# A change to a kernel

A Trainium2 kernel in raw Bass. Each change is traced through the code before it is run; then its result is given, and at the end why.

## The inputs

From the reference program:

~~~python
D_MODEL = 1024
BATCH = 1
SEQ = 128
DEPTH = 2
DEC_BATCH = 1
DEC_SEQ = 256
PAST_LEN = 128
GRID_W = 64
HEAD_DIM = 64
ATTN_HEADS = 8
ATTN_KV_HEADS = 2
ATTN_GROUP = ATTN_HEADS // ATTN_KV_HEADS
DIFF_HEADS = 4
DIFF_QK_DIM = 2 * HEAD_DIM
DIFF_V_DIM = 2 * HEAD_DIM
RWKV_HEADS = 8
RWKV_HEAD_DIM = 64
BRANCH_WIDTH = 512
W_LORA = 64
A_LORA = 64
G_LORA = 128
D_FF = 2816
Q_BLOCK = 128
N_BRANCH = 3
N_MOD = 9
ROPE_THETA = 10000.0
ROPE_AXIS_DIM = HEAD_DIM // 2
DEEPNORM_ALPHA = (2.0 * DEPTH) ** 0.25
DEEPNORM_BETA = (8.0 * DEPTH) ** -0.25
LN_EPS = 1e-5
RMS_EPS = 1e-6
RWKV_GN_EPS = 64e-5
A_Q_W = ATTN_HEADS * HEAD_DIM
A_KV_W = ATTN_KV_HEADS * HEAD_DIM
B_QK_W = DIFF_HEADS * DIFF_QK_DIM
B_V_W = DIFF_HEADS * DIFF_V_DIM
C_IN_W = 3 * BRANCH_WIDTH + 2 * W_LORA + 2 * A_LORA + G_LORA
IN_SPLITS = (N_BRANCH * D_MODEL, A_Q_W, A_KV_W, A_KV_W, B_QK_W, B_QK_W, B_V_W, C_IN_W)
IN_WIDTH = sum(IN_SPLITS)
kernel_name = 'hybrid_flow_prefix_trunk'
~~~

The reference program's inputs, by name, type and shape:

~~~text
x_prompt: float32 [1, 128, 1024]
x_sample: float32 [1, 256, 1024]
cache_attn_k: float32 [1, 2, 2, 128, 64]
cache_attn_v: float32 [1, 2, 2, 128, 64]
cache_diff_k: float32 [1, 2, 4, 128, 128]
cache_diff_v: float32 [1, 2, 4, 128, 128]
state_rwkv: float32 [1, 2, 2, 8, 64, 64]
c: float32 [1, 1024]
c_ctx: float32 [1024]
w_mod: float32 [2, 1024, 9216]
b_mod: float32 [2, 9216]
ln_g: float32 [2, 3, 1024]
ln_b: float32 [2, 3, 1024]
ffn_w_in: float32 [2, 2, 1024, 5632]
ffn_w_out: float32 [2, 2, 2816, 1024]
w_in: float32 [2, 1024, 7296]
qk_norm_g: float32 [2, 2, 64]
diff_lambda: float32 [2, 4, 64]
diff_subln_g: float32 [2, 128]
rwkv_mu: float32 [2, 1920]
rwkv_w0: float32 [2, 2, 512]
rwkv_w2: float32 [2, 2, 64, 512]
rwkv_a0: float32 [2, 2, 512]
rwkv_a2: float32 [2, 2, 64, 512]
rwkv_g2: float32 [2, 128, 512]
rwkv_k_k: float32 [2, 512]
rwkv_k_a: float32 [2, 512]
rwkv_r_k: float32 [2, 8, 64]
rwkv_gn_g: float32 [2, 512]
rwkv_gn_b: float32 [2, 512]
w_up: float32 [2, 3, 512, 1024]
w_out: float32 [2, 1024, 1024]
~~~

## The kernel

This version passes the check below. Parts that the changes do not touch are left out, as marked.

~~~python
import math
from contextlib import ExitStack
import numpy as np
import concourse.bass as bass
from concourse import mybir
ALU = mybir.AluOpType
ACT = mybir.ActivationFunctionType
AX_X = mybir.AxisListType.X
F32 = mybir.dt.float32
F32R = mybir.dt.float32r
D = 1024
KD = D // 128
# ... lines 13 to 16 left out
NCH = TOK // 128
PAST = 128
HD = 64
# ... lines 20 to 25 left out
NB = BW // 128
# ... lines 27 to 30 left out
GN_EPS = 64e-5
KAPPA = math.exp(-0.5)
SCALE = HD ** -0.5
# ... lines 34 to 39 left out
LEVELS = (1, 2, 4, 8, 16, 32)
NL = len(LEVELS) - 1
# ... lines 42 to 64 left out
def shape_constants():
# ... lines 66 to 69 left out
    c[:, CO_BLK:CO_BLK + 128] = (i[:, None] // HD == i[None] // HD)
    for m in range(128):
        first = m % 32 < 16
        c[m + 16 if first else m - 16, CO_ROT + m] = -1.0 if first else 1.0
        c[(m + HD) % 128, CO_SWAP + m] = 1.0
# ... lines 75 to 77 left out
    for p in range(128):
        axis, f = (p % HD) // 32, p % 16
# ... lines 80 to 102 left out
def plan_fillers():
    b0 = NB * NCH
# ... lines 105 to 173 left out
def plan_attention():
    units, set_turn, turn_unit = [], {}, []
    for tile in range(2 * NB):
        for c in range(NCH):
            n, u = len(set_turn), len(units)
            turns = [len(turn_unit) + i for i in range(2 if tile < NB else 1)]
            units.append({"c": c, "tile": tile, "u": u, "first": c == 0, "last": c == NCH - 1,
# ... lines 181 to 195 left out
    after = [first + -(-inner * (i + 1) // steps) for i in range(steps)]
# ... lines 197 to 199 left out
def build(nc, I, O):
# ... lines 201 to 208 left out
    def over(ap, n):
        return ap.rearrange("p (o w) -> p o w", o=1).to_broadcast([128, n, ap.shape[1]])
    glob = ExitStack()
    with glob:
        def sb(name, shape, dt=F32, ctx=glob):
            return ctx.enter_context(nc.sbuf_tensor(name, shape, dt))
        def sem(name):
            sems.append(glob.enter_context(nc.semaphore(name)))
            return sems[-1]
# ... lines 218 to 251 left out
        eps, half = lam[:, 8:12], lam[:, 12:12 + 2 * NQ].rearrange("p (d q) -> p d q", d=2)
# ... lines 253 to 272 left out
        with ExitStack() as ph:
            xrows = sb("xrows", [128, NCH, D], ctx=ph)
        with ExitStack() as mix:
            cmix = sb("cmix", [128, C_BLOCKS, TOK], ctx=mix)
            merged = sb("merged", [128, KD, TOK], ctx=mix)
            with ExitStack() as ph:
# ... lines 279 to 296 left out
                t1 = sb("t1", [128, TOK], ctx=ph)
                t2 = sb("t2", [128, TOK], ctx=ph)
                t3 = sb("t3", [128, TOK], ctx=ph)
                st = sb("st", [128, 4, 4], ctx=ph)
                rq = sb("rq", [128, 5, NCH, 2], ctx=ph)
                rsub = sb("rsub", [128, NCH], ctx=ph)
            with ExitStack() as ph:
                sb("gate2_kept", [128, KD, TOK], ctx=ph)
                lora_w = sb("lora_w", [128, BW], ctx=ph)
                lora_a = sb("lora_a", [128, BW], ctx=ph)
                lora_g = sb("lora_g", [128, BW], ctx=ph)
                vtok = sb("vtok", [128, NB, NQ, CH], ctx=ph)
                with ExitStack() as same:
                    out_lo = sb("out_lo", [128, KD, TOK], F32R, same)
                ar = sb("ar", [128, 2, 2, NQ, 2, CH], ctx=ph)
                btok = sb("btok", [128, 2 * NQ, CH], ctx=ph)
                ktok = sb("ktok", [128, 2 * NQ, CH], ctx=ph)
                xt = sb("xt", [128, 2 * NQ, CH], ctx=ph)
                xi = sb("xi", [128, 2 * NQ, CH], ctx=ph)
                ltm = sb("ltm", [128, 2 * NQ, CH], ctx=ph)
                guc = sb("guc", [128, 2, TOK], ctx=ph)
                tl = sb("tl", [128, 2 * NQ, CH], ctx=ph)
                kk = sb("kk", [128, TOK], ctx=ph)
                osum = sb("osum", [128, TOK], ctx=ph)
                ksum = sb("ksum", [128, 2, TOK], ctx=ph)
                sg = sb("sg", [128, 2, TOK], ctx=ph)
                aa = sb("aa", [128, 2, TOK], ctx=ph)
                cs = sb("cs", [128, 2, TOK], ctx=ph)
                zi = sb("zi", [128, 2, TOK], ctx=ph)
# ... lines 326 to 331 stand in the diff
                ksq = (guc[:, 0, :], guc[:, 1, :], tl[:, 0:NQ, :].rearrange("p q s -> p (q s)"),
                       tl[:, NQ:2 * NQ, :].rearrange("p q s -> p (q s)"))
                rn = ln_st[:, :].rearrange("p (c h) -> p c h", c=NCH)
        out_hi = xm_lo
        brc_hi, brc_lo = xm_hi[:, 0:NB, :], xm_hi[:, NB:2 * NB, :]
        grs, xts, btoks, ktoks = (gr2, gr), (xt2, xt), (btok2, btok), (ktok2, ktok)
        acc = [glob.enter_context(nc.psum_tensor(f"acc{i}", [128, 512], F32)) for i in range(ACC)]
        pb = [glob.enter_context(nc.psum_tensor(f"pb{i}", [128, 512], F32)) for i in range(4)]
        raw_in = [sem(f"raw_in{i}") for i in range(RAW)]
        hi_done, lo_done, chunk_used = sem("hi_done"), sem("lo_done"), sem("chunk_used")
        acc_free = [sem(f"acc_free{i}") for i in range(ACC)]
        mod_in = [sem(f"mod_in{i}") for i in range(MODR)]
        modx_in = [sem(f"modx_in{i}") for i in range(MODR)]
        mod_done = sem("mod_done")
        mod_row, mod_t = sem("mod_row"), sem("mod_t")
        dch, ach, pch = sem("dve_chain"), sem("act_chain"), sem("pool_chain")
        par_in, par_t, par_done = sem("par_in"), sem("par_t"), sem("par_done")
        xf_ready, xhi_ready, xm_ready, scaled = sem("xf_ready"), sem("xhi_ready"), sem("xm_ready"), sem("scaled")
        cond_ready, hhi_done, h_ready = sem("cond_ready"), sem("hhi_done"), sem("h_ready")
        d_ready, sq_ready, sq_used = (sem(n) for n in ("d_ready", "sq_ready", "sq_used"))
        tile_sum, tok_sums, stat_ready, spread_t = (sem(n) for n in ("tile_sum", "tok_sums", "stat_ready", "spread_t"))
        var_ready, std_done, n_ready, x_ready = (sem(n) for n in ("var_ready", "std_done", "n_ready", "x_ready"))
        lam_in, lam_b, lam_dot, lam_exp, lam_done = (sem(n) for n in ("lam_in", "lam_b", "lam_dot", "lam_exp", "lam_done"))
        pads, cin_ready, csum_ready, cmix_ready = (sem(n) for n in ("pads", "cin_ready", "csum_ready", "cmix_ready"))
        qsq_ready, qn_ready = sem("qsq_ready"), sem("qn_ready")
        rms_sums, rms_std, rms_inv, rms_spread = (sem(n) for n in ("rms_sums", "rms_std", "rms_inv", "rms_spread"))
        rot_done, rope_ready, swap_done, swap_ready = (sem(n) for n in ("rot_done", "rope_ready", "swap_done", "swap_ready"))
        cache_in, kt_done, kc_ready = (sem(n) for n in ("cache_in", "kt_done", "kc_ready"))
        vt_done, kout_t, kout_ready, kv_out = (sem(n) for n in ("vt_done", "kout_t", "kout_ready", "kv_out"))
        scored, max_done, exp_done, probs_ready = (sem(n) for n in ("scored", "max_done", "exp_done", "probs_ready"))
        probs_t, probs_t_ready, weighted_done = (sem(n) for n in ("probs_t", "probs_t_ready", "weighted_done"))
        tile_read, branch_hi, branch_ready = (sem(n) for n in ("tile_read", "branch_hi", "branch_ready"))
        sub_sq, sub_done = sem("sub_sq"), sem("sub_done")
        sig_done, gated, merged_done, merged_hi = (sem(n) for n in ("sig_done", "gated", "merged_done", "merged_hi"))
        lora_in, lora_act, vtok_t, vtok_ready = (sem(n) for n in ("lora_in", "lora_act", "vtok_t", "vtok_ready"))
        kk_sq, kk_ms, kk_std, rn_ready, rn_t, kk_ready = (
            sem(n) for n in ("kk_sq", "kk_ms", "kk_std", "rn_ready", "rn_t", "kk_ready"))
        lora_decay, decay_done, lora_rate, rate_done, sg_ready = (
            sem(n) for n in ("lora_decay", "decay_done", "lora_rate", "rate_done", "sg_ready"))
        z_ready, exps_done, key_raw, key_ready, ab_ready = (
            sem(n) for n in ("z_ready", "exps_done", "key_raw", "key_ready", "ab_ready"))
        tok_t, tok_ready, gram_done, gram_read = (sem(n) for n in ("tok_t", "tok_ready", "gram_done", "gram_read"))
        lt_ready = sem("lt_ready")
        ltm_ready, xt0_ready, xt_ready, xi_t, xi_ready = (
            sem(n) for n in ("ltm_ready", "xt0_ready", "xt_ready", "xi_t", "xi_ready"))
        tl_done, tl_ready, u_done, ut_done = (sem(n) for n in ("tl_done", "tl_ready", "u_done", "ut_done"))
        state_in, state_t, sp_ready = (sem(n) for n in ("state_in", "state_t", "sp_ready"))
# ... lines 379 to 386 stand in the diff
        init_in, x_in, init_t, init_done, y_t, y_done, y_rest, y_out = (
            sem(n) for n in ("init_in", "x_in", "init_t", "init_done", "y_t", "y_done", "y_rest", "y_out"))
        def linker(eng, chain):
            count = {}
            def done(ins, s):
                count[s.name] = count.get(s.name, 0) + 1
                ins.then_inc(s, 1)
                eng.wait_ge(s, count[s.name])
            def link(ins):
                done(ins, chain)
            def freed(ins, key):
                ins.then_inc(free_sem(key), 1)
                wait_freed(eng, key)
            return link, done, freed
        def early_bank(m):
            return pb[(m + 2) % 4]
        def lx_bank(n, d):
            return pb[d + 2 * (1 - n % 2)]
        def u_bank(n, d):
            return pb[d + 2 * (n % 2)]
        def gbank(key):
            if key == ("w", 0) or key == ("w", 1):
                return early_bank(key[1])
            return acc[group_no[key] % ACC]
        def wait_group(eng, key):
            eng.wait_ge(chunk_used, group_end[key] + 1)
# ... lines 413 to 427 left out
        def pre_rows(sy, v):
            rows = [(pst[0:72, 0, :], v("b_mod").rearrange("l (k p) -> (l k) p", p=128)),
# ... lines 430 to 440 left out
                    (pst[52:54, 1, 0:HD], v("qk_norm_g").rearrange("l s d -> (l s) d")),
                    (pst[52:54, 1, HD:128], v("qk_norm_g").rearrange("l s d -> (l s) d"))]
# ... lines 443 to 514 left out
        with nc.Block() as block:
# ... lines 516 to 529 left out
            def _(pe):
# ... lines 531 to 536 left out
                for k in range(KD):
                    if k >= 4:
                        pe.wait_ge(init_done, k - 2)
                    for c in range(NCH):
# ... lines 541 to 550 left out
            def _(dve):
                link, done, freed = linker(dve, dch)
                for i, e in enumerate((LN_EPS, RMS_EPS, GN_EPS, 1e-12)):
                    dve.memset(eps[:, i:i + 1], e)
# ... lines 555 to 574 left out
        with nc.Fori(0, DEPTH, hint_back_edge=True) as l:
# ... lines 576 to 603 left out
            with nc.Block() as block:
                @block.sync
                def _(sy):
# ... lines 607 to 699 left out
                    sy.wait_ge(y_done, NCH)
                    sy.wait_ge(y_rest, NCH)
# ... lines 702 to 705 left out
                def _(pe):
# ... lines 707 to 748 left out
                    def turn_values(n):
                        wait_freed(pe, V_KEYS[n])
                        open_group(("vt", n))
                        for c in range(NCH):
# ... lines 753 to 764 left out
                    def token_sums(col, of, first):
                        for c in range(NCH):
# ... lines 767 to 769 left out
                    def spread(bank, of):
                        for c in range(NCH):
                            mm = pe.matmul(bank[:, c * 128:(c + 1) * 128], of[:, c:c + 1].to_broadcast([128, 128]), ident,
# ... lines 773 to 862 left out
                    def head_sums(i):
                        pe.wait_ge(qsq_ready, i + 1)
                        for c in range(NCH):
# ... lines 866 to 888 left out
                    def expand(bank, by, col):
                        for c in range(NCH):
                            for hh in range(2):
                                mm = pe.matmul(bank[HALVES[hh], c * 128:(c + 1) * 128],
                                               by[:, c, col + hh:col + hh + 1].to_broadcast([128, CH]), ident, start=True, stop=True)
# ... lines 894 to 923 left out
                    def scores(un):
# ... lines 925 to 927 left out
                        for n, e in un["sets"]:
                            if n >= 2:
                                pe.wait_ge(exp_done, n - 1)
                            p = slice(HD * e, HD * e + HD)
# ... lines 932 to 954 left out
                    def weigh(un):
# ... lines 956 to 964 left out
                        for k in range(nk):
                            tok = 0 if c == 0 else k + 1
                            if tile < NB:
                                kv = 2 * tile // 4
                                for e in range(2):
                                    mm = pe.matmul(pb[3][HALVES[e], c * 128:(c + 1) * 128], va[:, tok, HD * kv:HD * kv + HD],
# ... lines 971 to 994 left out
                    for u, un in enumerate(units):
# ... lines 996 to 1000 left out
                        second = units[u - 1] if 1 <= u <= NB * NCH else None
# ... lines 1002 to 1021 left out
                    def key_sums():
                        for j in range(NB):
                            pe.wait_ge(kk_sq, j + 1)
                            for c in range(NCH):
# ... lines 1026 to 1033 left out
                    def prepare_decay(j, d):
                        if j == 0:
                            bank = pb[d]
                        else:
                            bank = (acc[3], pb[1])[d]
                            if d == 1 and j >= 2:
                                pe.wait_ge(xt_ready, 2 * (NL + 1) * (j - 1))
# ... lines 1041 to 1050 left out
                    def gram(j, p):
# ... lines 1052 to 1060 left out
                        else:
                            pe.wait_ge(xt_ready, 2 * (NL + 1) * j - 3 + p)
# ... lines 1063 to 1088 left out
                    def lx_ready(j, n, d):
                        pe.wait_ge(ltm_ready, 2 * NL * j + 2 * (n - 1) + d + 1)
                        pe.wait_ge(xi_ready, 2 * NL * j + 2 * (n - 1) + d + 1)
                    def u_ready(j, n, d):
                        pe.wait_ge(tl_ready, 2 * NL * j + 2 * (n - 1) + d + 1)
                        pe.wait_ge(xt_ready, 2 * (NL + 1) * j + 2 * (n - 1) + d + 1)
# ... lines 1095 to 1102 left out
                    def ut_quads(j, n, d, q):
                        out, cross = lx_bank(n, d)[:, q * CH:(q + 1) * CH], n == NL and d == 1
# ... lines 1105 to 1118 left out
                    def level_u0_lx1(j, n):
                        u_ready(j, n, 0)
                        lx_ready(j, n, 1)
                        for q in range(NQ):
                            uu = u_quads(j, n, 0, q) if n < NL else ut_quads(j, n, 0, q)
                            lx = lx_quads(n, 1, q)
                        uu.then_inc(u_done if n < NL else ut_done, 1)
                        lx.then_inc(tl_done, 1)
                    def level_ut(j, n, d):
                        if n == NL:
# ... lines 1129 to 1144 left out
                    def scan_right(j, i):
# ... lines 1146 to 1162 left out
                        if i == 0 and j >= 1:
                            pe.wait_ge(gn_moved, 2 * j)
# ... lines 1165 to 1168 left out
                    def scan_solve(j, i):
                        pe.wait_ge(r_ready, NSTEP * j + i + 1)
                        if i == 0:
                            pe.wait_ge(xt_ready, 2 * (NL + 1) * (j + 1))
                        for s, d, q in scan_chains(i):
                            mm = quads(slot(acc[0], 4 + s), xts[j % 2][:, NQ * d + q, :], rs[:, s, :], True, True)
                        mm.then_inc(sa_done, 1)
                    def scan_update(j, i):
                        chains = scan_chains(i)
                        pe.wait_ge(sas_ready, NSTEP * j + i + 1)
                        if i < NSTEP - 1:
                            for s, d, q in chains:
                                mm = quads(slot(acc[1], s), btoks[j % 2][:, NQ * d + q, :], sas[:, s, :], False, True)
                            mm.then_inc(sn_done, 1)
                            right_new(j, i + 1)
                        for s, d, q in chains:
                            mm = quads(slot(acc[2], q), sas[:, s, :], grs[j % 2][:, NQ * d + q, 0, :], False, i == NSTEP - 1)
                        if i == NSTEP - 1:
                            mm.then_inc(o_done, 1)
                    def turn_new(j):
                        pe.wait_ge(spo_ready, j + 1)
                        if j + 1 < NB:
                            pe.wait_ge(tok_ready, 4 * (j + 2))
                        else:
                            pe.wait_ge(out_done, j)
                        for d in range(2):
                            mm = quads(slot(acc[3], d), spo[:, d, :], id64, True, True)
                        mm.then_inc(spo_t, 1)
                    def tile_sums(j):
                        pe.wait_ge(o_read, j + 1)
                        pe.matmul(acc[2][:, 0:TOK], blk, osum[:, :], start=True, stop=True).then_inc(gn_mean, 1)
                        pe.wait_ge(bonus_in, j + 1)
# ... lines 1201 to 1207 stand in the diff
                    def tile_root(j):
                        pe.wait_ge(gnr_ready, j + 1)
                        expand(acc[2], gnr, 0).then_inc(gnr_t, 1)
                    def tile_gate(j):
                        pe.wait_ge(bonus_read, j + 1)
                        pe.matmul(acc[3][:, 0:TOK], lora_g[:, j * 128:(j + 1) * 128], cmix[:, 14, :], start=True, stop=True
                                  ).then_inc(out_gate, 1)
                    tail = [unit[0] for unit in fillers[len(units):]]
                    turn(units[-1])
                    filler(tail[0], None)
                    weigh(units[-1])
                    pe.wait_ge(lora_in, 48)
                    pe.wait_ge(lora_act, 2)
                    pe.wait_ge(exp_done, len(set_turn))
                    prepare_decay(0, 0)
                    prepare_decay(0, 1)
                    key_sums()
                    filler(tail[1], None)
                    sub_sums(units[-1])
                    prepare_rate(0, 0)
                    prepare_rate(0, 1)
                    filler(tail[2], None)
                    pe.wait_ge(kk_std, 1)
                    sub_spread_out(units[-1])
                    pe.wait_ge(rms_std, 1 + NB)
                    prepare_norm(0)
# ... lines 1234 to 1243 left out
                    for j in range(NB):
# ... lines 1245 to 1297 left out
                        for n in range(2, NL + 1):
# ... lines 1299 to 1307 left out
                            if n == NL:
                                start_states(j)
                            level_u0_lx1(j, n)
                            if old and n == NL:
                                tile_gate(s)
                                tile_root(s)
                            level_ut(j, n, 0 if n < NL else 1)
# ... lines 1315 to 1332 left out
                    tile_root(NB - 1)
# ... lines 1334 to 1349 left out
                    for n in range(2 * NCH):
# ... lines 1351 to 1357 left out
                def _(act):
# ... lines 1359 to 1370 left out
                    def modulate(s, base):
                        for m in range(KD):
# ... lines 1373 to 1376 left out
                            for gi, (a, b) in enumerate(GROUPS):
                                ins = act.activation(sq[:, m % 4, a:b], x[:, m, a:b], ACT.Identity,
                                                     scale=modv[:, 3 * s + 1, m, gi:gi + 1], bias=modv[:, 3 * s, m, gi:gi + 1])
# ... lines 1380 to 1410 left out
                    def norm_step(s, keyf, m):
                        if m == NSH:
                            link(act.activation(ln_st[:, 20:21], eps[:, 0:1], ACT.Sqrt))
# ... lines 1414 to 1419 left out
                    def root(s):
                        act.wait_ge(var_ready, s + 1)
                        done(act.activation(ln_st[:, 16:19], ln_st[:, 12:15], ACT.Sqrt, bias=eps[:, 0:1]), std_done)
                    def plain_norm(s):
                        for m in range(KD):
                            act.wait_ge(n_ready, KD * s + m + 1)
                            done(act.activation(x[:, m, :], x[:, m, :], ACT.Identity, scale=par[:, 72 + KD * s + m:73 + KD * s + m],
                                                bias=par[:, 96 + KD * s + m:97 + KD * s + m]), x_ready)
# ... lines 1428 to 1443 left out
                    def take(key):
                        wait_group(act, key)
                        bank = gbank(key)[:, 0:TOK]
                        if key[0] == "g":
# ... lines 1448 to 1450 left out
                            freed(act.activation(gate[:, key[2], :], bank, ACT.Tanh, scale=0.5), key)
# ... lines 1452 to 1461 left out
                    done(act.activation(rq[:, :, :, :].rearrange("p i c h -> p (i c h)"), pb[1][:, 0:30], ACT.Sqrt,
                                        scale=1.0 / HD, bias=eps[:, 1:2]), rms_std)
# ... lines 1464 to 1478 left out
                    def exps(un):
                        w = 128 if un["c"] == 0 else TOK
                        for n, _ in un["sets"]:
# ... lines 1482 to 1484 left out
                            done(act.activation(pr[:, n % 4, 0:w], pb[n % 2][:, 0:w], ACT.Exp, scale=SCALE,
                                           bias=st[:, n % 4, 1:2], accum_out=st[:, n % 4, 2:3]), exp_done)
# ... lines 1487 to 1492 left out
                    def sub_root(un):
                        act.wait_ge(rms_sums, 5 + un["tile"] - NB + 1)
                        done(act.activation(rsub[:, :], pb[3][:, 0:NCH], ACT.Sqrt, scale=1.0 / 128, bias=eps[:, 1:2]), rms_std)
# ... lines 1496 to 1501 left out
                    for u, un in enumerate(units):
# ... lines 1503 to 1511 left out
                        if 1 <= u <= NB * NCH:
# ... lines 1513 to 1521 left out
                    def prepare_decay(g):
# ... lines 1523 to 1527 left out
                        done(act.activation(sg[:, d, :], bank[:, 0:TOK], ACT.Tanh, scale=0.5, bias=half_bias[:, 4 * d + j:4 * d + j + 1]
                                       ), decay_done)
                    def prepare_rate(g):
# ... lines 1531 to 1535 left out
                        done(act.activation(aa[:, d, :], bank[:, 0:TOK], ACT.Tanh, scale=0.5,
                                            bias=half_bias[:, 8 + 4 * d + j:9 + 4 * d + j]), rate_done)
                    def key_factor(g):
                        j, d = g // 2, g % 2
                        done(act.activation(kt[:, d, :], aa[:, d, :], ACT.Identity, scale=small[:, 12 + j:13 + j],
                                            bias=small[:, 8 + j:9 + j]), key_part)
                    def prepare_square(j):
                        done(act.activation(ksq[j], cmix[:, 4 + j, :], ACT.Square, scale=par[:, 151 + j:152 + j]), kk_sq)
                    def prepare_roots():
                        act.wait_ge(kk_ms, 1)
                        done(act.activation(rn[:, :, :].rearrange("p c h -> p (c h)"), pb[2][:, 0:2 * NB * NCH], ACT.Sqrt,
                                            bias=eps[:, 3:4]), kk_std)
# ... lines 1548 to 1550 left out
                    def exp_reads(g):
                        d = g % 2
                        act.wait_ge(z_ready, g + 1)
                        link(act.activation((cs, sg)[d][:, d, :], zi[:, d, :], ACT.Exp, scale=-KAPPA))
                    def exp_writes(g):
                        d = g % 2
                        mine = (sg, cs)[d][:, d, :]
                        link(act.activation(mine, mine, ACT.Exp, scale=-KAPPA))
                    def exp_keys(g):
                        d = g % 2
                        link(act.activation(zi[:, d, :], zi[:, d, :], ACT.Exp, scale=KAPPA))
                    def exp_halves(g):
                        j, d = g // 2, g % 2
                        done(act.activation(eh[:, j % 2, d, :], half[:, d, :], ACT.Exp, scale=-KAPPA), exps_done)
                    def gram(j, p):
                        n, bank = 6 * j + p, pb[(p + 2) % 4]
                        if j >= 1 and p == 0:
                            act.wait_ge(ltm_ready, 2 * NL * j)
                        act.wait_ge(gram_done, n + 1)
                        done(act.activation(lt[:, 2 * p:2 * p + 2, :],
                                            bank[:, :].rearrange("p (u c) -> p u c", u=2)[:, :, 0:CH], ACT.Copy), lt_ready)
                    def copy_tok(j, d, i):
                        act.wait_ge(tok_t, 4 * j + 2 * d + i + 1)
                        done(act.activation((btoks, ktoks)[i][j % 2][:, NQ * d:NQ * d + NQ, :].rearrange("p q k -> p (q k)"),
                                            acc[3][:, 0:TOK], ACT.Copy), tok_ready)
                    def level_lx(j, n, d):
                        act.wait_ge(tl_done, 2 * NL * j + 2 * (n - 1) + d + 1)
                        done(act.activation(tl[:, NQ * d:NQ * d + NQ, :].rearrange("p q s -> p (q s)"), lx_bank(n, d)[:, 0:TOK], ACT.Copy
                                       ), tl_ready)
                    def scan_right(j, i):
                        w = len(scan_chains(i)) * CH
                        act.wait_ge(r_done, NSTEP * j + i + 1)
                        done(act.activation(rs[:, :, :].rearrange("p s v -> p (s v)")[:, 0:w], acc[0][:, 0:w], ACT.Copy), r_ready)
                    def scan_out(j):
                        act.wait_ge(o_done, j + 1)
                        if j >= 1:
                            act.wait_ge(brc_ready, j)
                        done(act.activation(osum[:, :], acc[2][:, 0:TOK], ACT.Copy), o_read)
                    def copy_new(j):
                        act.wait_ge(spo_t, j + 1)
                        done(act.activation(sld[:, :, j, :], acc[3][:, 0:2 * CH].rearrange("p (d k) -> p d k", d=2), ACT.Copy
                                       ), snew_ready)
# ... lines 1593 to 1602 stand in the diff
                                            bias=par[:, 167 + j:168 + j]), gn_taken)
                    def tile_high(j):
                        act.wait_ge(out_done, j + 1)
                        done(act.activation(brc_hi[:, j, :], osum[:, :], ACT.Copy), brc_hi_s)
                    tail = [unit[0] for unit in fillers[len(units):]]
                    ahead(tail[0])
                    for j in range(NB):
                        prepare_square(j)
                    take(tail[0])
                    act.wait_ge(weighted_done, len(units))
                    for g in range(2):
                        prepare_decay(g)
                    sub_square(units[-1])
                    ahead(tail[1])
                    take(tail[1])
                    prepare_roots()
                    sub_root(units[-1])
                    ahead(tail[2])
                    for g in range(2):
                        prepare_rate(g)
                    take(tail[2])
                    sub_high(units[-1])
                    act.wait_ge(branch_ready, 2 * NB)
                    for g in range(2):
                        ahead(("u", 1, g))
                        exp_reads(g)
                        exp_writes(g)
# ... lines 1630 to 1637 left out
                    for j in range(NB):
# ... lines 1639 to 1670 left out
                            copy_new(s)
                        if nxt:
                            prepare_rate(g0)
                            prepare_rate(g1)
                        if old:
                            scan_out(s)
                        level_lx(j, 2, 0)
                        if nxt:
                            exp_keys(g0)
                            exp_halves(g0)
                        level_lx(j, 2, 1)
                        if nxt:
                            key_factor(g0)
                        level_lx(j, 3, 0)
                        if nxt:
                            key_factor(g1)
                        level_lx(j, 3, 1)
                        if old:
                            tile_square(s)
                        level_lx(j, 4, 0)
                        if nxt:
                            exp_reads(g1)
                        level_lx(j, 4, 1)
                        if nxt:
                            exp_writes(g1)
                        level_lx(j, 5, 0)
# ... lines 1697 to 1704 stand in the diff
                        if old:
                            tile_affine(s)
                            tile_high(s)
                    scan_right(NB - 1, 0)
                    ahead(("u", 2, 0))
                    scan_right(NB - 1, 1)
                    scan_right(NB - 1, 2)
                    copy_new(NB - 1)
# ... lines 1713 to 1719 stand in the diff
                    for m in range(KD):
                        act.wait_ge(merged_done, KD + m + 1)
                        done(act.activation(out_hi[:, m, :], merged[:, m, :], ACT.Copy, scale=0.5), xhi_ready)
                        if m == 1:
                            ahead(("u", 2, 2))
                        if m == 4:
                            ahead(("u", 2, 3))
                    keyw = lambda m: ("w", m)
                    for m in range(KD):
                        ahead(("w", m))
                        norm_step(1, keyw, m)
                    root(1)
                    modulate(2, 3)
                    act.wait_ge(st_out, 32)
                    ffn(1)
                    root(2)
                    plain_norm(2)
                    for n in range(NCH):
                        act.wait_ge(y_t, n + 1)
                        done(act.activation(xrows[:, n // 2, n % 2 * 512:n % 2 * 512 + 512],
                                            (acc[0], acc[1], pb[1], pb[2])[n % 4][:, :], ACT.Copy), y_done)
                @block.gpsimd
                def _(pool):
                    link, done, freed = linker(pool, pch)
                    def scale_x():
                        pool.wait_ge(xm_ready, KD)
# ... lines 1746 to 1792 left out
                        done(pool.tensor_tensor(csum[:, i % 2, :], cin[:, i % 3, 0:386], cin[:, i % 3, 2:388], ALU.add
                                           ), csum_ready)
                    affine_x(0)
                    def mask(j, n, d):
                        if n == 1:
                            pool.wait_ge(lt_ready, 6 * j + 3 * d + 3)
                        at = 2 * NL * j + 2 * (n - 1) + d
                        if at >= 2:
                            pool.wait_ge(tl_done, at - 1)
                        o = CO_LEV + (2 * n + d) * CH
                        u = slice(NQ * d, NQ * d + NQ)
                        done(pool.tensor_tensor(ltm[:, u, :], lt[:, u, :], over(cst[:, o:o + CH], NQ), ALU.mult), ltm_ready)
                    def decay(g):
                        pool.wait_ge(decay_done, g + 1)
                        done(pool.tensor_scalar(sg[:, g % 2, :], sg[:, g % 2, :], 0.5, 0.5, ALU.mult, ALU.add), sg_ready)
                    def rate(g):
                        d = g % 2
                        pool.wait_ge(key_part, g + 1)
                        link(pool.tensor_scalar(aa[:, d, :], aa[:, d, :], 0.5, 0.5, ALU.mult, ALU.add))
                    def keys(g):
                        j, d = g // 2, g % 2
                        pool.wait_ge(key_raw, g + 1)
                        pool.wait_ge(kk_ready, j + 1)
                        if d == 0:
                            if j >= 2:
                                pool.wait_ge(bonus_in, j - 1)
                            link(pool.tensor_scalar(ksum[:, j % 2, :], kt[:, 0, :], 1.0, 0.0, ALU.mult, ALU.add))
# ... lines 1820 to 1825 stand in the diff
                                           ), brc_ready)
                    for g in range(2):
                        decay(g)
# ... lines 1829 to 1834 stand in the diff
                            decay(2 * j + 2)
                            decay(2 * j + 3)
# ... lines 1837 to 1842 stand in the diff
                            if n == 4 and nxt:
                                keys(2 * j + 2)
                        if nxt:
# ... lines 1846 to 1851 stand in the diff
                    affine_x(1)
                    norm_adds(2, lambda m: ("o", 1, m))
                @block.vector
                def _(dve):
                    link, done, freed = linker(dve, dch)
                    nsplit = [PRE]
                    def splits_to(n):
                        for c in range(nsplit[0], min(n + 1, NCHUNK)):
                            dve.wait_ge(hi_done, c + 1 - PRE)
                            w = chunk_len(chunk_list[c])
                            done(dve.tensor_tensor(w_lo[:, c % SPL, 0:w], raw[:, c % RAW, 0:w],
                                              w_hi[:, c % SPL, 0:w].bitcast(F32), ALU.subtract), lo_done)
                            nsplit[0] = c + 1
                    def ahead(key):
                        splits_to(chunk_no[key] + LOOK)
                    def low_tile(base, m):
                        dve.wait_ge(xhi_ready, KD * base + m + 1)
                        dve.tensor_tensor(xm_lo[:, m, :], sq[:, m % 4, :], xm_hi[:, m, :].bitcast(F32), ALU.subtract
                                          ).then_inc(xm_ready, 1)
                    def low():
                        for m in range(KD):
                            low_tile(0, m)
                    def residual(s, key, m):
                        wait_group(dve, key)
                        dve.wait_ge(scaled, s + 1)
                        for gi, (a, b) in enumerate(GROUPS):
                            ins = dve.scalar_tensor_tensor(out=x[:, m, a:b], in0=gbank(key)[:, a:b],
# ... lines 1879 to 1889 left out
                    def norm_residual(s, key, m):
                        if m == KD - 1 and s < 2:
                            splits_to(group_end[key] + LOOK + 1)
                        if m == NSH:
                            dve.wait_ge(tok_sums, 2 * s + 1)
                            done(dve.tensor_scalar(shift_c, pb[3][:, 0:NCH], -1.0 / (128 * NSH), None, ALU.mult), stat_ready)
# ... lines 1896 to 1905 left out
                    def layer_norm(s):
                        dve.wait_ge(tok_sums, 2 * s + 2)
                        done(dve.tensor_scalar(delta_c, pb[3][:, 4:4 + NCH], -1.0 / D, None, ALU.mult), stat_ready)
                        link(dve.tensor_tensor(ln_st[:, 9:12], delta_c, delta_c, ALU.mult))
                        done(dve.scalar_tensor_tensor(out=ln_st[:, 12:15], in0=pb[3][:, 8:8 + NCH], scalar=1.0 / D, in1=ln_st[:, 9:12],
                                                      op0=ALU.mult, op1=ALU.subtract), var_ready)
                        dve.wait_ge(std_done, s + 1)
                        done(dve.reciprocal(rstd_c, ln_st[:, 16:19]), stat_ready)
# ... lines 1914 to 1975 left out
                    def take_turned(n):
                        dve.wait_ge(vt_done, n + 1)
                        key = ("vt", n)
                        dst = va[:, 0:NCH, :] if n == 0 else vb[:, 0:NCH, (n - 1) * 128:n * 128]
                        freed(dve.tensor_copy(dst, gbank(key)[:, 0:TOK].rearrange("p (c v) -> p c v", c=NCH)), key)
# ... lines 1981 to 1984 left out
                    flat = rq[:, :, :, :].rearrange("p i c h -> p (i c h)")
                    done(dve.reciprocal(flat, flat), rms_inv)
# ... lines 1987 to 2031 left out
                    def normalise(un):
                        w = 128 if un["c"] == 0 else TOK
                        for n, e in un["sets"]:
                            s, p = n % 4, pr[:, n % 4, 0:w]
                            dve.wait_ge(exp_done, n + 1)
                            link(dve.reciprocal(st[:, s, 3:4], st[:, s, 2:3]))
# ... lines 2038 to 2054 left out
                    def sub_norm(un):
                        k = un["tile"] - NB + 1
                        dve.wait_ge(rms_std, 1 + k)
                        done(dve.reciprocal(rsub[:, :], rsub[:, :]), rms_inv)
# ... lines 2059 to 2114 left out
                    def key_roots():
                        dve.wait_ge(kk_std, 1)
                        done(dve.reciprocal(rn[:, :, :], rn[:, :, :]), rn_ready)
# ... lines 2118 to 2128 left out
                    def centre_sums(g):
                        d = g % 2
                        link(dve.tensor_scalar(half[:, d, :], chunked(cs[:, d, :])[:, :, CH - 1], 0.5, None, ALU.mult))
                        mid = half[:, d, :].rearrange("p (q o) -> p q o", o=1).to_broadcast([128, NQ, CH])
# ... lines 2133 to 2138 left out
                    def prepare_keys(g):
                        j, d = g // 2, g % 2
                        dve.wait_ge(key_part, g + 1)
# ... lines 2142 to 2179 left out
                    def add_u(j, n, d):
                        mine = xi[:, NQ * d:NQ * d + NQ, :].rearrange("p q s -> p (q s)")
                        dve.wait_ge(u_done, 2 * (NL - 1) * j + 2 * (n - 1) + d + 1)
                        done(dve.tensor_tensor(mine, mine, u_bank(n, d)[:, 0:TOK], ALU.add), xi_ready)
                    def add_ut(j, n, d):
                        u = slice(NQ * d, NQ * d + NQ)
                        dve.wait_ge(ut_done, 2 * NL * j + 2 * (n - 1) + d + 1)
                        mine = xts[j % 2][:, u, :].rearrange("p q s -> p (q s)")
                        if n == NL and d == 1:
# ... lines 2189 to 2191 left out
                    def scaled_states(out, new, by):
                        return dve.tensor_tensor(out, new.rearrange("p (s v) -> p s v", s=2),
                                                 by.rearrange("p (s o) -> p s o", o=1).to_broadcast([128, 2, CH]), ALU.mult)
                    def chain_factors(t, j, at):
                        flat = t[:, j % 2, :, :].rearrange("p d q -> p (d q)")
                        return flat[:, at[0]:NQ + at[1] + 1:NQ + at[1] - at[0]]
                    def scan_start(j):
                        dve.wait_ge(state_t, j + 1)
                        done(scaled_states(sp[:, 0:2, :], acc[1][:, 0:2 * CH], chain_factors(eh, j, (2, NQ - 1))), sp_ready)
                    def scan_solve(j, i):
                        w = len(scan_chains(i)) * CH
                        dve.wait_ge(sa_done, NSTEP * j + i + 1)
                        done(dve.tensor_copy(sas[:, :, :].rearrange("p s v -> p (s v)")[:, 0:w], acc[0][:, 4 * CH:4 * CH + w]), sas_ready)
                    def scan_state(j, i):
                        dve.wait_ge(sn_done, (NSTEP - 1) * j + i + 1)
                        done(scaled_states(sp[:, 0:2, :], acc[1][:, 0:2 * CH], chain_factors(gg, j, (2 + i, NQ - 2 - i))), sp_ready)
                        if i == 0:
                            done(scaled_states(sp[:, 2:4, :], acc[1][:, 2 * CH:4 * CH], chain_factors(gg, j, (0, 0))), sp_ready)
                        if i == 1:
                            done(scaled_states(spo[:, :, :], acc[1][:, 2 * CH:4 * CH], chain_factors(eh, j, (1, 0))), spo_ready)
                    def tile_bonus(j):
                        done(dve.scalar_tensor_tensor(out=guc[:, 0, :], in0=cmix[:, j, :], scalar=par[:, 159 + j:160 + j],
                                                 in1=ksum[:, j % 2, :], op0=ALU.mult, op1=ALU.mult), bonus_in)
                    def tile_centre(j):
                        dve.wait_ge(gn_mean, j + 1)
                        done(dve.scalar_tensor_tensor(out=osum[:, :], in0=acc[2][:, 0:TOK], scalar=-1.0 / HD, in1=osum[:, :],
                                                 op0=ALU.mult, op1=ALU.add), gn_moved)
# ... lines 2219 to 2231 stand in the diff
                    tail = [unit[0] for unit in fillers[len(units):]]
                    ahead(tail[0])
                    sub_read(units[-1])
                    ahead(tail[1])
                    key_roots()
                    sub_norm(units[-1])
                    ahead(tail[2])
                    sum_decays(0)
                    sub_scale(units[-1])
                    prepare_norm(0)
                    sub_low(units[-1])
                    centre_sums(0)
                    sum_decays(1)
                    centre_sums(1)
                    gate_pair(0)
                    prepare_queries(0)
                    gate_pair(1)
                    for g in range(2):
                        prepare_keys(g)
                    prepare_queries(1)
                    for g in range(2):
                        prepare_decayed(g)
                    gate_pair(2)
                    gate_pair(3)
                    ahead(("u", 1, 2))
                    for j in range(NB):
# ... lines 2258 to 2326 left out
                        if old:
                            tile_root(s)
# ... lines 2329 to 2344 left out
                    tile_root(NB - 1)
# ... lines 2346 to 2373 left out
                    for n in range(NCH, 2 * NCH):
# ... lines 2375 to 2380 left out
_OUTS = {"y_prompt": (1, TP, D), "y_sample": (1, TS, D), "new_attn_k": (1, DEPTH, 2, TP, HD), "new_attn_v": (1, DEPTH, 2, TP, HD),
         "new_diff_k": (1, DEPTH, 4, TP, 128), "new_diff_v": (1, DEPTH, 4, TP, 128),
         "new_state": (1, DEPTH, 2, 8, HD, HD)}
# ... lines 2384 to 2391 left out
    arrays, I, O = {}, {}, {}
# ... lines 2393 to 2395 left out
        I[name] = nc.dram_tensor(f"in_{name}", a.shape, _mybir.dt.from_np(a.dtype), kind="ExternalInput").ap()
# ... lines 2397 to 2404 left out
~~~

## The check

Each version is built for the chip and then run in the instruction-level simulator with its race detector on. The run must end, and the outputs must be finite and agree with the reference within bounds. A version can fail by a data race, a semaphore race, a deadlock, NaN or inf, wrong values, a read of memory that it has not written, or a refusal by the build. The simulator fills memory that was never written with NaN and refuses most reads of bytes that still belong to an earlier tile.

## Change 1, to the kernel above

~~~diff
--- before.py
+++ after.py
@@ -326,6 +326,7 @@
                 eh = sb("eh", [128, 2, 2, NQ], ctx=ph)
                 gg = sb("gg", [128, 2, 2, NQ], ctx=ph)
                 gnr = sb("gnr", [128, NCH, 2], ctx=ph)
+                root_of = sb("root_of", [128, 1], ctx=ph)
                 sp = sb("sp", [128, 4, CH], ctx=ph)
                 spo = sb("spo", [128, 2, CH], ctx=ph)
                 sld = sb("sld", [128, 2, NB, CH], ctx=ph)
@@ -379,8 +380,8 @@
         r_done, r_ready, sa_done, sas_ready = (sem(n) for n in ("r_done", "r_ready", "sa_done", "sas_ready"))
         sn_done, o_done, o_read = (sem(n) for n in ("sn_done", "o_done", "o_read"))
         spo_ready, spo_t, snew_ready, st_out = (sem(n) for n in ("spo_ready", "spo_t", "snew_ready", "st_out"))
-        gn_mean, gn_moved, gn_taken, gn_var, gnr_ready, gnr_t, key_part = (
-            sem(n) for n in ("gn_mean", "gn_moved", "gn_taken", "gn_var", "gnr_ready", "gnr_t", "key_part"))
+        gn_mean, gn_moved, gn_taken, gn_var, gn_scaled, gnr_ready, gnr_t, key_part = (
+            sem(n) for n in ("gn_mean", "gn_moved", "gn_taken", "gn_var", "gn_scaled", "gnr_ready", "gnr_t", "key_part"))
         bonus_in, bonus_sum, bonus_read, out_gate, out_done = (
             sem(n) for n in ("bonus_in", "bonus_sum", "bonus_read", "out_gate", "out_done"))
         brc_hi_s, brc_ready = sem("brc_hi_done"), sem("brc_ready")
@@ -1201,7 +1202,7 @@
                         pe.wait_ge(snew_ready, j + 1)
                         pe.matmul(acc[3][:, 0:TOK], blk, guc[:, 0, :], start=True, stop=True).then_inc(bonus_sum, 1)
                     def tile_var(j):
-                        pe.wait_ge(gn_taken, 3 * j + 1)
+                        pe.wait_ge(gn_taken, 2 * j + 1)
                         for c in range(NCH):
                             mm = pe.matmul(acc[2][:, 2 * c:2 * c + 2], guc[:, 1, c * 128:(c + 1) * 128], heads2, start=True, stop=True)
                         mm.then_inc(gn_var, 1)
@@ -1593,10 +1594,6 @@
                     def tile_square(j):
                         act.wait_ge(gn_moved, 2 * j + 1)
                         done(act.activation(guc[:, 1, :], osum[:, :], ACT.Square), gn_taken)
-                    def tile_std(j):
-                        act.wait_ge(gn_var, j + 1)
-                        done(act.activation(gnr[:, :, :].rearrange("p c h -> p (c h)"), acc[2][:, 0:2 * NCH], ACT.Sqrt, scale=1.0 / HD,
-                                            bias=eps[:, 2:3]), gn_taken)
                     def tile_affine(j):
                         act.wait_ge(gn_moved, 2 * j + 2)
                         done(act.activation(osum[:, :], osum[:, :], ACT.Identity, scale=par[:, 163 + j:164 + j],
@@ -1697,8 +1694,6 @@
                         if nxt:
                             exp_keys(g1)
                             exp_halves(g1)
-                        if old:
-                            tile_std(s)
                         level_lx(j, 5, 1)
                         if not nxt:
                             ahead(("u", 1, 3))
@@ -1713,7 +1708,6 @@
                     scan_right(NB - 1, 3)
                     scan_out(NB - 1)
                     tile_square(NB - 1)
-                    tile_std(NB - 1)
                     tile_affine(NB - 1)
                     tile_high(NB - 1)
                     ahead(("u", 2, 1))
@@ -1820,6 +1814,10 @@
                         else:
                             link(pool.tensor_tensor(ksum[:, j % 2, :], ksum[:, j % 2, :], kt[:, 1, :], ALU.add))
                         done(pool.tensor_tensor(aa[:, d, :], aa[:, d, :], kk[:, :], ALU.mult), key_ready)
+                    def tile_root(j):
+                        pool.wait_ge(gn_scaled, j + 1)
+                        flat = gnr[:, :, :].rearrange("p c h -> p (c h)")
+                        done(pool.tensor_tensor(flat, flat, root_of[:, 0:1].to_broadcast([128, 2 * NCH]), ALU.pow), gnr_ready)
                     def tile_low(j):
                         pool.wait_ge(brc_hi_s, j + 1)
                         done(pool.tensor_tensor(brc_lo[:, j, :], osum[:, :], brc_hi[:, j, :].bitcast(F32), ALU.subtract
@@ -1829,6 +1827,7 @@
                     for g in range(2):
                         rate(g)
                         keys(g)
+                    link(pool.memset(root_of[:, :], -0.5))
                     for j in range(NB):
                         nxt, old = j + 1 < NB, j >= 1
                         if nxt:
@@ -1837,6 +1836,8 @@
                         for n in range(1, NL + 1):
                             mask(j, n, 0)
                             mask(j, n, 1)
+                            if n == NL and old:
+                                tile_root(j - 1)
                             if n == 3 and nxt:
                                 rate(2 * j + 2)
                                 rate(2 * j + 3)
@@ -1846,6 +1847,7 @@
                             keys(2 * j + 3)
                         if old:
                             tile_low(j - 1)
+                    tile_root(NB - 1)
                     tile_low(NB - 1)
                     norm_adds(1, lambda m: ("w", m))
                     low(3)
@@ -2219,13 +2221,14 @@
                         dve.wait_ge(bonus_sum, j + 1)
                         done(dve.tensor_tensor(guc[:, 0, :], cmix[:, 8 + j, :], acc[3][:, 0:TOK], ALU.mult), bonus_read)
                     def tile_root(j):
-                        dve.wait_ge(gn_taken, 3 * j + 2)
-                        done(dve.reciprocal(gnr[:, :, :], gnr[:, :, :]), gnr_ready)
+                        dve.wait_ge(gn_var, j + 1)
+                        done(dve.tensor_scalar(gnr[:, :, :].rearrange("p c h -> p (c h)"), acc[2][:, 0:2 * NCH], 1.0 / HD, GN_EPS,
+                                               ALU.mult, ALU.add), gn_scaled)
                     def tile_norm(j):
                         dve.wait_ge(gnr_t, j + 1)
                         done(dve.tensor_tensor(osum[:, :], osum[:, :], acc[2][:, 0:TOK], ALU.mult), gn_moved)
                     def tile_out(j):
-                        dve.wait_ge(gn_taken, 3 * j + 3)
+                        dve.wait_ge(gn_taken, 2 * j + 2)
                         link(dve.tensor_tensor(osum[:, :], osum[:, :], guc[:, 0, :], ALU.add))
                         dve.wait_ge(out_gate, j + 1)
                         done(dve.tensor_tensor(osum[:, :], osum[:, :], acc[3][:, 0:TOK], ALU.mult), out_done)
~~~

### Trace

1. The hunks, in order.
- `root_of`, a [128,1] fp32 SBUF tensor, is added before `sp`, `spo`, `sld`.
- Semaphore `gn_scaled` is added.
- PE `tile_var` waits `gn_taken` 2j+1 instead of 3j+1.
- ACT `tile_std` is removed, with both its calls.
- Pool gains `tile_root`: wait `gn_scaled`, in-place pow on `gnr`, increment `gnr_ready`.
- Pool gains a memset of `root_of` to -0.5 before the j loop.
- Pool calls `tile_root(j - 1)` after the masks of n == NL, and `tile_root(NB - 1)` before the last `tile_low`.
- DVE `tile_root` reads `acc[2]`, writes `gnr`, increments `gn_scaled`. `tile_out` waits 2j+2 instead of 3j+3.

2. Counts of `gn_taken`. The remaining printed increments are `tile_square(j)` and `tile_affine(j)`. For j=0 the values are 1, 2; for j=1 they are 3, 4; for j=3 they are 7, 8. `tile_var` waits 1, 3, 7, which is the square. `tile_out` waits 2, 4, 8, which is the affine. ACT's `done` waits for each increment, so the values arrive in order. The counts match.

3. `gn_scaled` and `gnr_ready`. One DVE instruction per j raises `gn_scaled`, and Pool waits j+1. One Pool instruction per j raises `gnr_ready`, and PE's `tile_root` waits j+1. Each has one incrementing engine. Is the new semaphore treated as the others across the layer loop? It is made by `sem`, which runs `sems.append(...)`, the same list that holds its neighbours. The resetting lines are left out. The core has 256 semaphores, of which some are reserved, and the printed names do not give a total, because RAW, ACC and MODR are left out.

4. Arithmetic. The old chain was sqrt(sum/HD + eps[:,2]) and then the reciprocal; `eps` index 2 is `GN_EPS`. The new one is `acc[2] * 1.0 / HD + GN_EPS`, then pow with -0.5. These are the same function, and the base is positive since the input is a sum of squares plus 64e-5. The flattening `p (c h)` agrees with column 2c+hh written by `tile_var` and read by `expand`. TOK is 384 and NCH is 3, so six columns are written and six read.

5. Operand legality. The Trainium skill says GpSimd cannot access PSUM. Pool's operands are `gnr` and `root_of`, both SBUF, and the PSUM read is on DVE with one PSUM input and fp32 data. The broadcast gives [128,6] against [128,6], with partitions in dim 0. Whether pow is accepted as a Pool tensor_tensor operation the Trainium skill does not say; this remains a residual build risk, not a shown fault.

6. First write of `root_of`. `link(pool.memset(root_of[:, :], -0.5))` runs before the j loop and waits on its own completion; the first pow is at j=1. It runs again in each pass of the layer loop. So the read is always of written bytes.

7. Could the memset hit an attention buffer sharing those bytes? It follows `keys(1)`, which waits `key_raw` 2 and `kk_ready` 1. `key_raw` comes from DVE `prepare_keys`, issued after `sub_low(units[-1])`. `kk_ready` depends on PE `prepare_norm(0)`, placed after `sub_spread_out(units[-1])`. The last attention unit's printed work is thus behind it on DVE and PE. ACT's last attention item, `sub_high`, precedes `act.wait_ge(branch_ready, 2 * NB)`. The addresses of `sp`, `spo`, `sld` shift slightly; the first-phase tensors that could lie under them are left out. `out_lo` is entered after `vtok` and before `ar`, so the shift does not move it.

8. `gnr` hazards. DVE writes `gnr` for j; the last reader was PE's expand for j-1. DVE has passed `dve.wait_ge(gnr_t, j + 1)` in `tile_norm(j-1)` before that. The pow for j-1 precedes `gnr_ready`, which precedes that expand. Pool's read of DVE's write is closed by `gn_scaled`; PE's read of Pool's write by `gnr_ready`.

9. `acc[2]` hazards. PE writes six columns and raises `gn_var`; DVE reads after `dve.wait_ge(gn_var, j + 1)`. PE's next printed write for this tile is the expand, behind `gnr_ready`, hence behind Pool and the DVE read. The next tile's scan is behind `gn_moved` 2j. No collision of PE and DVE on the bank appears.

10. Orders lost with `tile_std`. ACT no longer waits `gn_var`, yet `tile_square(j+1)` overwrites `guc[:, 1, :]`, which PE read in `tile_var(j)`. ACT waits `gn_moved` 2(j+1)+1; that comes from DVE `tile_centre(j+1)`, which follows DVE `tile_root(j)` and its `gn_var` wait. Closed. `tile_norm` overwrites `osum` after ACT's square read it: `gn_var` follows `gn_taken` 2j+1. Closed too.

11. Can the Pool placement form a cycle? For j=1, s=0. `mask(1,5,1)` has at=19 and waits `tl_done` 18, the level 4 product of d=1. PE then does `level_u0_lx1(1, 5)`, which needs both level 5 masks; Pool issues these before `tile_root(0)`. PE then waits `gnr_ready` 1 in `tile_root(s)`. Pool needs `gn_scaled` 1, hence `gn_var` 1. The old ACT `tile_std(s)` stood before `level_lx(j, 5, 1)`, and the before-version completed, so `tile_var(s)` could not depend on that copy. The square is issued after `level_lx(j, 3, 1)`. The PE side closes.

12. The pow now stands in front of `keys(2 * j + 3)`. Question: does DVE wait for that `key_ready` before `tile_root(s)`? If it did, DVE would wait on Pool and Pool on `gn_scaled`. The lines before DVE's `tile_root(s)` are left out, so no cycle is shown. `keys(2j+2)`, at n == 4, still runs ahead of the pow.

13. The last tile. After j=3 Pool runs `tile_low(2)`, which needs `brc_hi_s` 3; ACT issues `tile_high(2)` in its loop before `scan_right(3,0)`. Then `tile_root(3)` waits `gn_scaled` 4, and `scan_out(3)` needs `brc_ready` 3, given by `tile_low(2)` earlier. `tile_low(3)` follows the pow on which its own input depends. No cycle.

14. Weighing. Every printed hazard closes. The riskiest new access is Pool's in-place pow on `gnr`, closed by `pool.wait_ge(gn_scaled, j + 1)` before it and `gnr_ready` after. Residual risks are the unseen DVE order in step 12 and the acceptance of pow in step 5. The forecast is a pass.

Verdict before the run: it passes the check (chance of passing: 77 in 100).

### Result

The version passed the check. It also gave the right result on a Trainium2 chip.

## Why change 1 passed

A near version failed with a data race:

~~~text
RaceCondition: Single-core race (core 0)
WRITE(root_of) without proper synchronization with prior op WRITE(t1) which is Activation instruction #410, but this WRITE is only synchronized with Activation instructions through #409.
Prior Instruction I-12929 : ACT Activation wait:S[tile_read]>=4 out=[dt.float32@t1_set:[[384, 128], [1, 384]]] in=[dt.float32@t2_set:[[384, 128], [1, 384]], 0, 1, 0] func=ActivationFunctionType.Square  update:S[sub_sq]++1
Current Instruction I-14271 :  PL Memset wait:S[sg_ready]>=2 out=[dt.float32@root_of_set:[[1, 128], [1, 1]]] mode=Const constant=3204448256  update:S[pool_chain]++1
~~~

From that version to this one:

~~~diff
--- before.py
+++ after.py
@@ -1825,8 +1825,8 @@
                     for g in range(2):
                         decay(g)
-                    link(pool.memset(root_of[:, :], -0.5))
                     for g in range(2):
                         rate(g)
                         keys(g)
+                    link(pool.memset(root_of[:, :], -0.5))
                     for j in range(NB):
                         nxt, old = j + 1 < NB, j >= 1
~~~

The delicate spot is the first write of `root_of`. The message shows that its bytes were also written as the earlier tensor `t1`, by the ACT Square that raises `sub_sq`, instruction #410. That is `sub_square(units[-1])`, which ACT issues directly after its two `prepare_decay` calls.

In the near version the memset stood after the two Pool `decay` calls. `decay` waits `pool.wait_ge(decay_done, g + 1)`, so Pool knew ACT only through the second `prepare_decay`. That fits "only synchronized with Activation instructions through #409", and `sg_ready` >= 2 in the memset's wait is Pool's own `done`.

Here the memset follows `rate(g)` and `keys(g)`. `rate` begins with `pool.wait_ge(key_part, g + 1)`. Only `key_factor` raises `key_part`, and it reads the `aa` that `prepare_rate` writes. ACT issues `prepare_rate` after `sub_square`, and its `done` waits for each completion, so #410 is finished before `key_part` reaches 1. The call lines of the first `key_factor` are left out, but this data dependence places them.

The rule, from the message and the code: when a new SBUF tensor reuses an earlier tensor's bytes, a compute engine's first write to any of those bytes must be synchronized with the earlier tensor's last accesses to the same bytes, on every engine. The pass confirms this for the checker; the separate chip result was also right.

The trace in hindsight. Step 7 decided it: it asked whether the memset could hit an older buffer and noted that it follows `keys(1)`. It reached the right place with an incomplete reason. It relied on `key_raw` and `kk_ready` for DVE and PE. For ACT it gave only ACT's own order around `sub_high`, without the `key_part` wait that ties Pool to ACT.

False in step 7: "the first-phase tensors that could lie under them are left out". `t1`, `t2` and `t3` are printed, and the message names `t1`.

Step 14 named the pow on `gnr` as the riskiest access; the near version's run shows the memset of `root_of` was more exposed.

The result settles the doubts of steps 5 and 12: the build accepts pow on Pool and no deadlock occurs. Steps 3 and 12 met left-out lines.

To carry over. When a change adds an SBUF tensor in a scope that reuses an earlier scope's bytes, check that the compute engine making the first write to any of those bytes is already ordered, by a semaphore wait or a barrier that drains, behind the completion of every engine's last access to the same bytes through the old tensors, its own included (for its own, an explicit drain serves too), for an initialising memset as well.
